# A change to a kernel

A Trainium2 kernel in Tile. Each change is traced through the code before it is run; then its result is given, and at the end why.

## The inputs

From the reference program:

~~~python
D_MODEL = 1024
BATCH = 1
SEQ = 1024
DEPTH = 1
N_META = 16
CHUNK = 64
EPS = 1e-6
HG_HEADS = 4
HG_DIM = 128
HG_WIDTH = HG_HEADS * HG_DIM
GD_HEADS = 4
GD_DK = 128
GD_DV = 128
CONV_W = 4
N_GROUPS = 4
EXPERTS_PER_GROUP = 8
N_EXPERTS = N_GROUPS * EXPERTS_PER_GROUP
TOP_K_FINE = 2
D_FF_EXPERT = 512
MOE_BLOCK = 128
PROJ_SIZES = (HG_WIDTH, HG_WIDTH, HG_WIDTH, HG_WIDTH,
              GD_HEADS * GD_DK, GD_HEADS * GD_DK, GD_HEADS * GD_DV, GD_HEADS * GD_DV,
              GD_HEADS, GD_HEADS, D_MODEL, D_MODEL)
D_PROJ = sum(PROJ_SIZES)
kernel_name = 'hybrid_hgrn2_gdn_hmoe_block'
_drawn_inputs = setup_inputs
def setup_inputs(seed: int = 0) -> dict:
    key = jax.random.key(seed)
    ks = jax.random.split(key, 24)
    f32 = jnp.float32
    nrm = lambda k, shape, scale: jax.random.normal(k, shape, f32) * scale
    dt = jnp.exp(jax.random.uniform(ks[7], (DEPTH, GD_HEADS), f32, math.log(1e-3), math.log(1e-1)))
    return {
        'x': nrm(ks[0], (BATCH, SEQ, D_MODEL), 1.0),
        'meta_tokens': nrm(ks[1], (N_META, D_MODEL), 1.0),
        'hg_lb_logits': nrm(ks[2], (DEPTH + 1, HG_WIDTH), 0.5),
        'norm_mix_g': 1.0 + nrm(ks[3], (DEPTH, D_MODEL), 0.01),
        'w_in': nrm(ks[4], (DEPTH, D_MODEL, D_PROJ), D_MODEL ** -0.5),
        'gd_conv_w': nrm(ks[5], (DEPTH, CONV_W, 2 * GD_HEADS * GD_DK + GD_HEADS * GD_DV), CONV_W ** -0.5),
        'gd_A_log': jnp.log(jax.random.uniform(ks[6], (DEPTH, GD_HEADS), f32, 1.0, 16.0)),
        'gd_dt_bias': dt + jnp.log(-jnp.expm1(-dt)),
        'hg_norm_g': 1.0 + nrm(ks[8], (DEPTH, HG_DIM), 0.01),
        'gd_norm_g': 1.0 + nrm(ks[9], (DEPTH, GD_DV), 0.01),
        'hg_up': nrm(ks[10], (DEPTH, HG_WIDTH, D_MODEL), HG_WIDTH ** -0.5),
        'gd_up': nrm(ks[11], (DEPTH, GD_HEADS * GD_DV, D_MODEL), (GD_HEADS * GD_DV) ** -0.5),
        'w_out': nrm(ks[12], (DEPTH, D_MODEL, D_MODEL), D_MODEL ** -0.5),
        'norm_ffn_g': 1.0 + nrm(ks[13], (DEPTH, D_MODEL), 0.01),
        'router_group_w': nrm(ks[14], (DEPTH, D_MODEL, N_GROUPS), D_MODEL ** -0.5),
        'router_group_b': nrm(ks[15], (DEPTH, N_GROUPS), 0.01),
        'router_expert_w': nrm(ks[16], (DEPTH, D_MODEL, N_EXPERTS), D_MODEL ** -0.5),
        'router_expert_b': nrm(ks[17], (DEPTH, N_EXPERTS), 0.01),
        'w_gate': nrm(ks[18], (DEPTH, N_EXPERTS, D_MODEL, D_FF_EXPERT), D_MODEL ** -0.5),
        'w_up': nrm(ks[19], (DEPTH, N_EXPERTS, D_MODEL, D_FF_EXPERT), D_MODEL ** -0.5),
        'w_down': nrm(ks[20], (DEPTH, N_EXPERTS, D_FF_EXPERT, D_MODEL), D_FF_EXPERT ** -0.5),
        'final_norm_g': 1.0 + nrm(ks[21], (D_MODEL,), 0.01),
    }
def setup_inputs(seed=0):
    import zlib
    import numpy as np
    out = dict(_drawn_inputs(seed))
    spreads = {}
    factors = {'norm_mix_g': 13.736,
     'hg_norm_g': 37.228,
     'gd_norm_g': 31.992,
     'router_group_b': 64.0,
     'router_expert_b': 32.584,
     'final_norm_g': 30.106,
     'norm_ffn_g': 8.0,
     'router_group_w': 3.304,
     'router_expert_w': 3.322,
     'w_gate': 3.111,
     'w_up': 2.895,
     'w_down': 2.9}
    for name, (base, spread) in spreads.items():
        noise = np.random.default_rng([zlib.crc32(name.encode()), seed]).standard_normal(out[name].shape)
        drawn = base * np.exp(spread * noise) if base else spread * noise
        out[name] = jnp.asarray(drawn.astype(out[name].dtype))
    for name, factor in factors.items():
        out[name] = (out[name] * factor).astype(out[name].dtype)
    return out
~~~

## The kernel

This version passes the check below. Parts that the changes do not touch are left out, as marked.

~~~python
import math
from contextlib import ExitStack
import concourse.bass as bass
import concourse.tile as tile
from concourse import mybir
from concourse.masks import make_identity
from concourse._compat import with_exitstack
F32 = mybir.dt.float32
F32R = mybir.dt.float32r
I32 = mybir.dt.int32
I8 = mybir.dt.int8
AF = mybir.ActivationFunctionType
ALU = mybir.AluOpType
AX = mybir.AxisListType
PSUM = bass.MemoryType.PSUM
DRAM = bass.MemoryType.DRAM
P = 128
SEQ = 1024
NM = 16
T = SEQ + NM
D = 1024
KD = D // P
NH = 4
NC = SEQ // P
# ... lines 25 to 27 left out
def block_kernel(ctx, tc, x, meta_tokens, hg_lb_logits, norm_mix_g, w_in, gd_conv_w, gd_A_log, gd_dt_bias,
# ... lines 29 to 33 left out
    V = nc.vector
    x2 = x[0]
    w_in2 = w_in[0]
    const = ctx.enter_context(tc.tile_pool(name="const", bufs=1))
# ... lines 38 to 41 left out
    dr = ctx.enter_context(tc.tile_pool(name="dr", bufs=1, space=DRAM))
# ... lines 43 to 48 left out
    def split(hi, lo, src, eng=V):
        act(out=hi, in_=src, func=AF.Copy)
        return eng.tensor_tensor(out=lo, in0=src, in1=hi.bitcast(F32), op=ALU.subtract)
    def rowbc(ap, n):
        return bass.AP(tensor=ap.tensor, offset=ap.offset, ap=[[0, P], [1, n]])
# ... lines 54 to 65 left out
    mix = ctx.enter_context(tc.tile_pool(name="mix", bufs=1, side="right"))
    wp = ctx.enter_context(tc.tile_pool(name="wp", bufs=2, side="right"))
# ... lines 68 to 71 left out
    with tc.tile_pool(name="vw", bufs=1, side="right") as vw:
        gmix = vw.tile([P, D], F32, name="gmix")
        vws = []
        def vload(j):
            wr = vw.tile([P, KD, 260], F32, name="vwr", tag="vwr", bufs=2)
# ... lines 77 to 79 left out
            wh = vw.tile([P, KD, 260], F32R, name=f"vwh{j}")
            wl = vw.tile([P, KD, 260], F32R, name=f"vwl{j}")
# ... lines 82 to 84 left out
        for c in chunks:
# ... lines 86 to 89 left out
            src = meta_tokens if c == 0 else x2[(c - 1) * P:c * P]
# ... lines 91 to 110 left out
        for c in chunks:
# ... lines 112 to 114 left out
            for j in range(2):
                wh, wl = vws[j]
# ... lines 117 to 131 left out
        V.tensor_scalar(pq, pi, 31, None, op0=ALU.bitwise_and)
# ... lines 133 to 148 left out
        V.tensor_tensor(mf, af, cf, op=ALU.mult)
# ... lines 150 to 161 left out
        V.tensor_scalar(idb, jf, pf, None, op0=ALU.is_equal)
# ... lines 163 to 171 left out
    cols = const.tile([P, 72], F32, name="cols")
# ... lines 173 to 175 left out
    V.tensor_tensor(lmax, l0, l1, op=ALU.max)
# ... lines 177 to 189 left out
    V.tensor_scalar(lbb, lb, 0.5, 0.5, op0=ALU.mult, op1=ALU.add)
    hgg, gdg = cols[:, 56:57], cols[:, 57:58]
# ... lines 192 to 194 left out
    nc.sync.dma_start(out=dtb, in_=rowbc(gd_dt_bias, NH))
    negA = cb.tile([P, NH], F32, name="negA")
    pexp(negA, alog)
# ... lines 198 to 205 stand in the diff
    NT = SEQ // CB
    NB = NBB + NX
    BIG = 1.0e6
    def iota(name, n, base=0, step=1, cm=0):
        a = const.tile([P, n], I32, name=name + "i", tag="iotai")
# ... lines 211 to 215 left out
    io128 = iota("io128", P)
    iox = iota("iox", NX)
    thr = iota("thr", NT, base=CB, step=CB)
# ... lines 219 to 222 left out
    V.tensor_scalar(tri, io128, pid, None, op0=ALU.is_gt)
# ... lines 224 to 229 left out
        return bass.AP(tensor=a.tensor, offset=a.offset, ap=[[P, P], [CS, NC], [1, P]])
    def by_block(a):
        return bass.AP(tensor=a.tensor, offset=a.offset, ap=[[16 * P + 16, 64], [P, 16], [1, 16]])
# ... lines 233 to 236 left out
    h2_dr = dr.tile([SEQ + 1, D], F32, name="h2_dr")
# ... lines 238 to 241 left out
    def proj(col, blocks, evac):
        wr = wp.tile([P, KD, P], F32, name="wr", tag="wr", bufs=2)
        nc.sync.dma_start(out=wr, in_=w_in_v[:, :, col:col + P])
        wh = wp.tile([P, KD, P], F32R, name="wh", tag="wh")
        wl = wp.tile([P, KD, P], F32R, name="wl", tag="wl")
        lo = split(wh, wl, wr)
        for t0, n in blocks:
            ps = pj()
            for k in range(KD):
# ... lines 251 to 253 left out
                last = nc.tensor.matmul(ps[:, :n], wl[:, k], a, start=False, stop=(k == KD - 1))
# ... lines 255 to 264 left out
    def rs_(name, shape, bufs=2):
# ... lines 266 to 270 left out
    def headout(ops, bias, gcol, gate, dst):
# ... lines 272 to 284 left out
        lo, last = yield
# ... lines 286 to 299 left out
    def spill(dst, func, scale=1.0):
# ... lines 301 to 312 left out
    def gdn(h, lo):
# ... lines 314 to 357 left out
        V.tensor_reduce(out=ssk[0:NM, 0:1], in_=sqm, op=ALU.add, axis=AX.X)
# ... lines 359 to 368 left out
        V.tensor_scalar(ssk, ssk, EPS, None, op0=ALU.add)
# ... lines 370 to 394 left out
        nn, at = dg, dt_
        for q in range(4):
            p_ = pr("pkk")
            for c in range(2):
                cc = q * 2 + c
                nc.tensor.matmul(p_[:, c * 256:(c + 1) * 256], kq[:, cc, 0, :],
                                 kq[:, cc].rearrange("p a t -> p (a t)"), start=True, stop=True,
                                 skip_group_check=True)
# ... lines 403 to 413 left out
        V.memset(bass.AP(tensor=xb.tensor, offset=xb.offset, ap=[list(xb.ap[0]), [17, 16]]), 1.0)
# ... lines 415 to 421 left out
        for src, dst in ((xb, xx_dr[j]), (tb, t_dr[j])):
# ... lines 423 to 429 left out
        lo, after = yield
# ... lines 431 to 453 left out
        for m in (32, 64):
            nj = 64 // m
            for q in range(2):
# ... lines 457 to 468 left out
                for c in range(4):
                    for jj in range(nj):
# ... lines 471 to 474 left out
                        if m == 32:
                            nc.tensor.matmul(c3(pt)[r, c, l], xrr, y3[r, c, l], start=True, stop=True,
                                             skip_group_check=True)
# ... lines 478 to 519 left out
    def hgrn(h, lo):
# ... lines 521 to 535 left out
        off = 0
# ... lines 537 to 560 left out
        def blocks(n, of):
            ps = pr("hps")
            for c in range(NC):
                for b in range(4):
                    g = slice(c * P + b * 32, c * P + b * 32 + 32)
                    nc.tensor.matmul(ps[b * 32:b * 32 + 32, c * n:(c + 1) * n], kr[:, g], of(q[:, g]), start=True, stop=True,
                                     skip_group_check=True)
# ... lines 568 to 572 left out
        off = 0
# ... lines 574 to 648 left out
        V.scalar_tensor_tensor(al2, ga, 0.0, negAb, op0=ALU.max, op1=ALU.mult)
# ... lines 650 to 692 left out
        los.append([f() for f in todo[i]])
# ... lines 694 to 704 left out
    first = [0]
# ... lines 706 to 719 left out
    if "oa" in dbg:
        for kind, h in heads:
            nm, t_ = ("ob", ob_dr) if kind == "g" else ("oa", oa_dr)
# ... lines 723 to 726 left out
    hf_dr = dr.tile([SEQ + 1, D], F32, name="hf_dr")
    lg = const.tile([P, NC, 36], F32, name="lg")
    rp = ctx.enter_context(tc.tile_pool(name="rp", bufs=1))
    rawp = ctx.enter_context(tc.tile_pool(name="rawp", bufs=1))
# ... lines 731 to 733 left out
    def r_(name, shape, dt=F32):
        return rp.tile(shape, dt, name=name)
    def bc(a, shape):
        return a.to_broadcast(shape)
    GROUPS = ((0, 4), (4, 7), (7, 8))
    NA = 2 * NC
    ohe = r_("ohe", [P, 2, NC, NE])
    moh = r_("moh", [P, NC, NE], F32R)
# ... lines 742 to 747 stand in the diff
        V.tensor_reduce(out=mx, in_=vals, op=ALU.max, axis=AX.X)
        V.tensor_tensor(hot, vals, bc(mx[:, :, None], [P, HC, n]), op=ALU.is_equal)
        V.scalar_tensor_tensor(hot, hot, -100.0, bc(io128[:, None, 0:n], [P, HC, n]), op0=ALU.mult, op1=ALU.add)
        ix = r_(name + "ix", [P, HC])
        V.tensor_reduce(out=ix, in_=hot, op=ALU.min, axis=AX.X)
        V.tensor_tensor(hot, bc(ix[:, :, None], [P, HC, n]), bc(iom[:, None, 0:n], [P, HC, n]), op=ALU.is_equal)
# ... lines 754 to 773 stand in the diff
        l1 = first_max("s1" + h, sel, NE, ohe[:, 0, cs])
        V.scalar_tensor_tensor(sel, ohe[:, 0, cs], -2.0e30, sel, op0=ALU.mult, op1=ALU.add)
        l2 = first_max("s2" + h, sel, NE, ohe[:, 1, cs])
        V.tensor_tensor(ohb1.rearrange("p (a c) e -> p a c e", a=2)[:, :, cs], ohe[:, :, cs],
                        bc(tok1[:, None, cs, None], [P, 2, HC, NE]), op=ALU.mult)
        last = V.tensor_tensor(moh[:, cs], ohe[:, 0, cs], ohe[:, 1, cs], op=ALU.add)
        with tc.issue_after(last.ins):
            gd = r_("gd" + h, [P, HC, 4])
            V.tensor_tensor(gd, lgh[:, :, 0:4], bc(gmx[:, :, None], [P, HC, 4]), op=ALU.subtract)
            ge = r_("ge" + h, [P, HC, 4])
            pexp(ge.rearrange("p c g -> p (c g)"), gd.rearrange("p c g -> p (c g)"))
            d2 = r_("d2" + h, [P, HC])
# ... lines 786 to 788 left out
    off = r_("off", [P, NC + 1, NE])
    pos = r_("pos", [P, 2, NC])
    ohts = []
    f2 = lambda a: a.rearrange("p a c -> p (a c)")
    def place(c0, c1):
        HC, cs = c1 - c0, slice(c0, c1)
        if c0 == 0:
            ohts.extend(rp.tile([P, NC, P], F32R, name=f"oht{a}", tag=f"ohs{a}") for a in range(2))
        oht = ohts
        prk = pr("prk")
        mohf = moh[:, cs].rearrange("p c e -> p (c e)")
        nc.tensor.matmul(prk[:, 128:128 + HC * NE], ones, mohf, start=True, stop=True, skip_group_check=True)
# ... lines 801 to 806 stand in the diff
        rank = r_("rank" + str(c0), [P, HC, NE])
        V.tensor_tensor(rank, prk[:, 0:HC * NE].rearrange("p (c e) -> p c e", c=HC), off[:, cs], op=ALU.add)
        t4 = rp.tile([P, 2, HC, NE], F32, name="t4", tag="t4")
        V.tensor_tensor(t4, ohe[:, :, cs], bc(rank[:, None], [P, 2, HC, NE]), op=ALU.mult)
        V.tensor_reduce(out=pos[:, :, cs], in_=t4, op=ALU.add, axis=AX.X)
# ... lines 812 to 818 stand in the diff
    nc.sync.dma_start(out=gffn, in_=rowbc(norm_ffn_g, D))
    nc.sync.dma_start(out=hf_dr[0:1], in_=gffn[0:1])
    nc.sync.dma_start(out=h2_dr[0:1], in_=gffn[0:1])
    wrt = tl.tile([P, KD, 36], F32, name="wrt")
    nc.sync.dma_start(out=wrt[:, :, 0:4], in_=router_group_w[0].rearrange("(k p) n -> p k n", p=P))
    nc.sync.dma_start(out=wrt[:, :, 4:36], in_=router_expert_w[0].rearrange("(k p) n -> p k n", p=P))
    V.tensor_tensor(wrt, wrt, cols[:, 64:72, None].to_broadcast([P, KD, 36]), op=ALU.mult)
    brt = tl.tile([P, 36], F32, name="brt")
    nc.sync.dma_start(out=brt[:, 0:4], in_=rowbc(router_group_b, 4))
    nc.sync.dma_start(out=brt[:, 4:36], in_=rowbc(router_expert_b, 32))
    def bo(name, shape):
        return tl.tile(shape, F32R, name=name, tag="bo", bufs=2)
    def w3(load):
        wr = wp.tile([P, 8, P], F32, name="uw", tag="wr", bufs=2)
        load(wr)
        wh = wp.tile([P, 8, P], F32R, name="uwh", tag="wh")
        wl = wp.tile([P, 8, P], F32R, name="uwl", tag="wl")
        split(wh, wl, wr)
        return wh, wl
    def transposed(h2, hT, k0, k1):
        ps = pr("phT")
        for k in range(k0, k1):
            nc.tensor.transpose(out=ps[:, (k - k0) * P:(k - k0 + 1) * P], in_=h2[:, k * P:(k + 1) * P], identity=ident)
        act(out=hT[:, k0:k1], in_=c3(ps)[:, 0:k1 - k0], func=AF.Copy)
    D3 = 3 * D // 4
    def begin(h2):
        hT = wp.tile([P, KD, P], F32, name="hT", tag="wl")
        transposed(h2, hT, 0, 4)
        transposed(h2, hT, 4, 6)
        hf = wp.tile([P, D], F32, name="hff", tag="wh")
        ss = tl.tile([P, 2], F32, name="ss2", tag="ss2", bufs=2)
        act(out=hf[:, 0:D3], in_=h2[:, 0:D3], func=AF.Square, accum_out=ss[:, 0:1])
        V.tensor_scalar(ss[:, 0:1], ss[:, 0:1], 1.0 / D, EPS, op0=ALU.mult, op1=ALU.add)
        return hT, hf, ss
    def finish(cc, h2, hT, hf, ss):
# ... lines 854 to 867 stand in the diff
            nc.gpsimd.tensor_tensor(hf, hf, gffn, op=ALU.mult)
        else:
            V.scalar_tensor_tensor(hf, h2, rs, gffn, op0=ALU.mult, op1=ALU.mult)
        nc.sync.dma_start(out=hf_dr[ts], in_=hf)
        nc.sync.dma_start(out=h2_dr[ts], in_=h2)
    def routed(c0, c1):
        ges.append(choose(c0, c1))
        place(c0, c1)
    for hv in range(2):
        hs = slice(hv * H, (hv + 1) * H)
        if hv == 0:
            old = [rp.tile([P, 2, H], F32, name=f"old{a}", tag=f"ohs{a}") for a in range(2)]
        oh = rawp.tile([P, 8, H], F32R, name="oh", tag="oh")
        tgs = rawp.tile([P, 4, H], F32, name="tgs", tag="tg")
        ol = bo("ol", [P, 8, H])
        for k in range(8):
            t_ = wp.tile([P, H], F32, name="old", tag="st", bufs=3) if hv else old[k % 2][:, k // 2 % 2]
            nc.sync.dma_start(out=t_, in_=(oa_dr if k < 4 else ob_dr)[k % 4][:, hs])
            split(oh[:, k], ol[:, k], t_)
        mm = [mix.tile([P, 8, H], F32R, name=f"mm{g}", tag=f"xh{g}") for g in range(2)]
        for n in range(8):
# ... lines 889 to 892 left out
            wh, wl = w3(ldu)
# ... lines 894 to 914 left out
        for q in range(4):
            wo = bo("wo", [P, 2, 8, 256])
            for g in range(2):
                wr = wp.tile([P, 8, P], F32, name="wor", tag="wr", bufs=2)
                cs = slice(q * 256 + g * P, q * 256 + (g + 1) * P)
                nc.sync.dma_start(out=wr, in_=wo_v[:, :, cs])
                split(wo[:, 0, :, g * P:(g + 1) * P], wo[:, 1, :, g * P:(g + 1) * P], wr)
            qs = slice(q * 256, (q + 1) * 256)
            for c in range(4):
                ts = slice(c * P, (c + 1) * P)
# ... lines 925 to 932 left out
                if q == 3:
                    if c > 0:
                        finish(*pend)
                    if hv and c == 3:
                        ges.append(choose(*GROUPS[1]))
                    pend = (hv * 4 + c, h2s[c]) + begun
# ... lines 939 to 964 stand in the diff
    ohx = r_("ohx", [P, NE])
    nohx = r_("nohx", [P, NE])
    ktmp = r_("ktmp", [P, NE])
    kcol = r_("kcol", [P, 1])
    def pick(after):
        with tc.issue_after(after.ins):
            V.tensor_scalar(key[:, ND:], keys[:, ND:], float(-NE), None, op0=ALU.add)
            V.scalar_tensor_tensor(key[:, 0:ND], off[:, NC, 0:ND], float(NE), keys[:, 0:ND], op0=ALU.mult, op1=ALU.add)
            V.tensor_tensor(ktmp, key, ident[:, 0:NE], op=ALU.mult)
            V.tensor_reduce(out=kcol, in_=ktmp, op=ALU.add, axis=AX.X)
            V.tensor_scalar(ktmp, key, kcol, None, op0=ALU.is_gt)
            V.tensor_reduce(out=rank, in_=ktmp, op=ALU.add, axis=AX.X)
            V.tensor_scalar(perm, io128[0:NE, 0:NE], rank[0:NE], None, op0=ALU.is_equal)
            ps = pr("prk2")
            nc.tensor.matmul(ps[0:1, 0:NE], pid[0:NE], perm, start=True, stop=True, skip_group_check=True)
            V.tensor_copy(pei, ps[0:1, 0:NE])
            V.tensor_copy(pef, ps[0:1, 0:NE])
# ... lines 982 to 1002 stand in the diff
        with tc.issue_after(after.ins):
            for (c0, c1), ge in zip(GROUPS, ges):
                cs = slice(c0, c1)
                gs = r_("gs" + str(c0), [P, c1 - c0])
                V.tensor_reduce(out=gs, in_=ge, op=ALU.add, axis=AX.X)
                V.scalar_tensor_tensor(gs, wts[:, 1, cs], 1.0, gs, op0=ALU.add, op1=ALU.mult)
                V.reciprocal(wts[:, 0, cs], gs)
                V.tensor_tensor(wts[:, 1, cs], wts[:, 1, cs], wts[:, 0, cs], op=ALU.mult)
            V.tensor_copy(wtp[:, 0], wtf)
            V.tensor_tensor(wtp[:, 1], wtf, wtp[:, 0].bitcast(F32), op=ALU.subtract)
# ... lines 1013 to 1023 stand in the diff
        V.tensor_scalar(kcol, rank, float(ND) - 0.5, float(CB - CL), op0=ALU.is_lt, op1=ALU.mult)
        V.scalar_tensor_tensor(kcol, rank, float(NF) - 0.5, kcol, op0=ALU.is_gt, op1=ALU.mult)
        dsh = r_("dsh", [NE, NE], F32R)
        V.tensor_scalar(dsh, ident[0:NE, 0:NE], kcol[0:NE], None, op0=ALU.mult)
        psh = pr("psh")
# ... lines 1029 to 1041 stand in the diff
        V.tensor_reduce(out=nx, in_=gtx, op=ALU.add, axis=AX.X)
        zne = ktmp
        V.tensor_tensor(zne, nx, ohx, op=ALU.mult)
        xb = r_("xb", [P, 1])
        V.tensor_reduce(out=xb, in_=zne, op=ALU.add, axis=AX.X)
        V.tensor_scalar(xb, xb, 1.0, None, op0=ALU.max)
        V.tensor_tensor(nx, nx, zne, op=ALU.subtract)
        V.memset(zne, 0.0)
        xend = r_("xend", [P, NE])
        V.tensor_tensor_scan(xend, nx, zne, 0.0, op0=ALU.add, op1=ALU.add)
        V.tensor_scalar(xend, xend, xb, None, op0=ALU.add)
        xst = r_("xst", [P, NE])
        V.tensor_tensor(xst, xend, nx, op=ALU.subtract)
        V.tensor_tensor(xst, xst, nohx, op=ALU.mult)
        exs = r_("exs", [P, 2, NC])
        for a in range(2):
            t8 = rp.tile([P, NC, NE], F32, name="t8", tag="t4")
            V.tensor_tensor(t8, ohe[:, a], bc(xst[:, None, :], [P, NC, NE]), op=ALU.mult)
# ... lines 1060 to 1063 left out
        V.tensor_reduce(out=pb, in_=gt2, op=ALU.add, axis=AX.X)
        slot = r_("slot", [P, NA])
        V.scalar_tensor_tensor(slot, pb, -float(CB), posf, op0=ALU.mult, op1=ALU.add)
        blk = r_("blk", [P, NA])
        V.tensor_tensor(blk, pb, f2(exs), op=ALU.add)
        V.scalar_tensor_tensor(blk, pb, 0.0, blk, op0=ALU.is_gt, op1=ALU.mult)
# ... lines 1070 to 1075 left out
        V.tensor_tensor(ohc[:, :, 0:NX].rearrange("p (a c) b -> p a c b", a=2), ohb.rearrange("p (a c) b -> p a c b", a=2),
                        bc(tok1[:, None, :, None], [P, 2, NC, NX]), op=ALU.mult)
        for a in range(2):
            V.tensor_tensor(ohc[:, :, (a + 1) * NX:(a + 2) * NX], ohb, bc(wtp[:, a, :, None].bitcast(F32), [P, NA, NX]), op=ALU.mult)
        po = spread(oht, ohc, 3 * NX)
        rows(po[:, 0:NX], S1)
        V.tensor_copy(wsl[:, S1], po[:, NX:2 * NX])
        V.tensor_tensor(wsl[:, S1], wsl[:, S1], po[:, 2 * NX:], op=ALU.add)
        gt3 = rp.tile([1, NX, NE], F32, name="gt3", tag="ohb1")
        V.tensor_tensor(gt3, bc(xend[0:1, None, :], [1, NX, NE]), bc(iox[0:1, :, None], [1, NX, NE]), op=ALU.is_le)
        xe = r_("xe", [1, NX])
        V.tensor_reduce(out=xe, in_=gt3, op=ALU.add, axis=AX.X)
# ... lines 1088 to 1090 left out
        V.tensor_scalar(xei, xe, float(NE - 1), None, op0=ALU.min)
        V.tensor_scalar(nxi[:, 0:1], xend[0:1, NE - 1:NE], -1.0, 0.0, op0=ALU.add, op1=ALU.max)
        V.tensor_scalar(nxi[:, 1:2], xend[0:1, NE - 1:NE], 1.0, None, op0=ALU.is_gt)
    wg_e = w_gate[0].rearrange("e (p k) f -> e p (k f)", p=P)
# ... lines 1095 to 1104 stand in the diff
        nc.gpsimd.memset(xg, 0.0)
    raws = []
# ... lines 1107 to 1116 stand in the diff
    hxp = c3(hxp)
    hT = mo.tile([P, 2, 4, CB], F32R, name="hT")
    turn = {"h": 0, "l": 0, "x": 0, "p": 0, "y": 0}
    def next_(key, n):
        turn[key] += 1
# ... lines 1122 to 1127 stand in the diff
        ring.append(ring.pop(0))
# ... lines 1129 to 1150 stand in the diff
        xgv = xg.rearrange("t (p k) -> t k p", k=KD)
        for g in range(2):
            ps = pr("pxg")
            for k in range(4):
                nc.tensor.transpose(out=ps[:, k * P:k * P + CB], in_=xgv[:CB, g * 4 + k],
                                    identity=ident[:CB, :CB])
            last = split(xTh[:, g * 4:g * 4 + 4], xTl[:, g * 4:g * 4 + 4], c3(ps)[:, :, :CB])
        return xTh, xTl, last
    def stage_gu(xTs, load):
        pgu = []
        for j, src in enumerate((wg_e, wu_e)):
            pss = [pr("pgu") if i and j else psp.tile([P, 512], F32, name="pgu", tag="pj") for i in range(len(xTs))]
            for q in range(2):
                wq = wload(load, src, q)
                for k in range(4):
                    kk = q * 4 + k
                    wh, wl = wq[k // 2]
                    s = slice((k % 2) * 512, (k % 2 + 1) * 512)
                    for ps, (xTh, xTl, _) in zip(pss, xTs):
                        nc.tensor.matmul(ps[:CB], xTh[:, kk], wh[:, s], start=(kk == 0), stop=False)
                        nc.tensor.matmul(ps[:CB], xTl[:, kk], wh[:, s], start=False, stop=False)
                        nc.tensor.matmul(ps[:CB], xTh[:, kk], wl[:, s], start=False, stop=(kk == 7))
            pgu.append(pss)
        hhs = []
        for i, (pg, pu) in enumerate(zip(*pgu)):
            act(out=sg[:CB], in_=pg[:CB], func=AF.Silu)
            hh = rp.tile([P, 512], F32, name="mhh1", tag="ohb1") if i else hh0
            V.tensor_tensor(hh[:CB], sg[:CB], pu[:CB], op=ALU.mult)
            hhs.append(hh)
        return hhs
    def stage_h(hhs):
        r = []
        for i, hh in enumerate(hhs):
            hv = hh.rearrange("t (p k) -> t k p", k=4)
            ps = pr("phh")
            for k in range(4):
                nc.tensor.transpose(out=ps[:, k * P:k * P + CB], in_=hv[:CB, k], identity=ident[:CB, :CB])
            if i:
                hx = rp.tile([P, 2, 4, CB], F32R, name="hx", tag="ohs1")
            else:
                hx = hT
            hTh, hTl = hx[:, 0], hx[:, 1]
            split(hTh, hTl, c3(ps)[:, :, :CB])
            r.append((hTh, hTl))
        return r
    def stage2(cols, load, hTs):
        pys = [[pr("pyd")[:CB] for _ in range(2)] for _ in hTs]
        for q in range(2):
            wq = wload(load, wd_e, q)
            for k in range(2):
                kk = q * 2 + k
                wh, wl = wq[k]
                for py, (hTh, hTl) in zip(pys, hTs):
                    for g in range(2):
                        s = slice(g * 512, (g + 1) * 512)
                        nc.tensor.matmul(py[g], hTh[:, kk], wh[:, s], start=(kk == 0), stop=False)
                        nc.tensor.matmul(py[g], hTl[:, kk], wh[:, s], start=False, stop=False)
                        nc.tensor.matmul(py[g], hTh[:, kk], wl[:, s], start=False, stop=(kk == 3))
        for py, (ridx, wcol) in zip(pys, cols or ()):
            yt = yts[next_("y", 2)]
            for g in range(2):
# ... lines 1212 to 1218 stand in the diff
        for g in range(2):
            ps = pr("pxg")
            for k in range(4):
                nc.tensor.transpose(out=ps[:, k * P:(k + 1) * P], in_=xgv[:, g * 4 + k], identity=ident)
            if g:
                V.tensor_copy(xT[:, 4:8], c3(ps))
            else:
                act(out=xT[:, 0:4], in_=c3(ps), func=AF.Copy)
        return xT
    def pair_mm(ps, lhsT, ws, s, start, stop):
        for hs, w in zip(HALVES, ws):
            nc.tensor.matmul(ps[hs], lhsT[:, hs], w[2][:, s], start=start, stop=stop, skip_group_check=True)
    def pair_gu(xT, loads):
        pgu = []
# ... lines 1233 to 1239 stand in the diff
            pgu.append(ps)
        act(out=sg, in_=pgu[0], func=AF.Silu)
        V.tensor_tensor(hh0, sg, pgu[1], op=ALU.mult)
# ... lines 1243 to 1245 left out
        ps = pr("phh")
        for k in range(4):
            nc.tensor.transpose(out=ps[:, k * P:(k + 1) * P], in_=hv[:, k], identity=ident)
        act(out=hxp, in_=c3(ps), func=AF.Copy)
        return hxp
# ... lines 1251 to 1257 stand in the diff
                    pair_mm(py[g], hx[:, kk], ws, slice(k * 1024 + g * 512, k * 1024 + (g + 1) * 512), kk == 0, kk == 3)
        if cols is not None:
# ... lines 1260 to 1271 stand in the diff
            nc.sync.dma_start(out=wr, in_=src[e][:, o:o + w])
        return ld
    def by_index(ix):
        er = nc.values_load(ix, engines=[mybir.EngineType.SP], min_val=0, max_val=NE - 1)
# ... lines 1276 to 1282 stand in the diff
        a, b = (NF * c // (NPR - 1) for c in (c, c + 1))
        steps += [(NF + c,)] + full[a:b]
# ... lines 1285 to 1297 stand in the diff
            if i == XG:
# ... lines 1299 to 1319 stand in the diff
            down(*pend)
# ... lines 1321 to 1339 stand in the diff
    FS = 768
    gfin = xgs[1]
# ... lines 1342 to 1348 stand in the diff
    V.tensor_copy(rowf, lridx)
    rowc = mo.tile([P, NC], F32, name="rowc")
    V.tensor_scalar(rowc, chunk0, rowf, -1.0, op0=ALU.subtract, op1=ALU.mult)
    def h2load(c):
        nc.sync.dma_start(out=accs[c][0], in_=h2_dr[1 + c * P:1 + (c + 1) * P])
    def normout(c):
# ... lines 1355 to 1360 left out
        last = V.scalar_tensor_tensor(acc[1][:, 0:FS], acc[0][:, 0:FS], rs, gfin[:, 0:FS], op0=ALU.mult, op1=ALU.mult)
# ... lines 1362 to 1364 left out
        return last
    (pyl,) = down(pend[0], None, *pend[2:])
    yh, yl = whs[next_("h", len(whs))], wls[next_("l", len(wls))]
    ohl = whs[next_("h", len(whs))].rearrange("p (c t) -> p c t", c=NC)
    V.tensor_tensor(ohl, bc(io128[:, None, :], [P, NC, P]), bc(rowc[:, :, None], [P, NC, P]), op=ALU.is_equal)
    for c in range(NC):
        h2load(c)
    for g in range(2):
        s = slice(g * 512, (g + 1) * 512)
        act(out=yh[:LN, s], in_=pyl[g][:LN], func=AF.Copy, scale=lwcol[:LN])
        V.scalar_tensor_tensor(yl[:LN, s], pyl[g][:LN], lwcol[:LN], yh[:LN, s].bitcast(F32), op0=ALU.mult, op1=ALU.subtract)
    for c in range(NC):
        for g in range(2):
            s = slice(g * 512, (g + 1) * 512)
            ps = pr("pfin")
            nc.tensor.matmul(ps, ohl[:LN, c], yh[:LN, s], start=True, stop=False)
            nc.tensor.matmul(ps, ohl[:LN, c], yl[:LN, s], start=False, stop=True)
            V.tensor_tensor(accs[c][0][:, s], accs[c][0][:, s], ps, op=ALU.add)
        last = normout(c)
# ... lines 1384 to 1393 stand in the diff
            V.tensor_copy(gi[:, 0:1], tabi[:, bass.ds(i + NBB + 1, 1)])
            wc = mo.tile([P, 1], F32, name="ovw")
            V.tensor_copy(wc, wsl[:, bass.ds(i + NBB + 1, 1)])
# ... lines 1397 to 1404 stand in the diff
_INS = ['x', 'meta_tokens', 'hg_lb_logits', 'norm_mix_g', 'w_in', 'gd_conv_w', 'gd_A_log', 'gd_dt_bias',
        'hg_norm_g', 'gd_norm_g', 'hg_up', 'gd_up', 'w_out', 'norm_ffn_g', 'router_group_w', 'router_group_b',
        'router_expert_w', 'router_expert_b', 'w_gate', 'w_up', 'w_down', 'final_norm_g']
_OUTS = [((1, 1024, 1024), 'float32')]
def kernel(**inputs):
# ... lines 1410 to 1414 left out
    for name in _INS:
        a = _np.ascontiguousarray(inputs[name])
        arrays[f"in_{name}_dram"] = a
        args.append(nc.dram_tensor(f"in_{name}_dram", a.shape, mybir.dt.from_np(a.dtype), kind="ExternalInput").ap())
    for i, (shape, dtype) in enumerate(_OUTS):
        dt = mybir.dt.from_np(_np.dtype(dtype))
        args.append(nc.dram_tensor(f"out_{i}_dram", shape, dt, kind="ExternalOutput").ap())
# ... lines 1422 to 1426 left out
~~~

## The check

Each version is built for the chip and then run in the instruction-level simulator with its race detector on. The run must end, and the outputs must be finite and agree with the reference within bounds. A version can fail by a data race, a semaphore race, a deadlock, NaN or inf, wrong values, a read of memory that it has not written, or a refusal by the build. The simulator fills memory that was never written with NaN and refuses most reads of bytes that still belong to an earlier tile. Tile gives a tile its slot at its first write; tiles of one tag take their slots in the order in which the code first writes them, while other ready work may be reordered; a deadlock over slots is found when the kernel is built.

## Change 1, to the kernel above

~~~diff
--- before.py
+++ after.py
@@ -198,8 +198,8 @@
     V.tensor_scalar(negA, negA, -1.0, None, op0=ALU.mult)
     NE, NX, CB = 32, 24, 112
     CL = P // 2
-    ND = NE - 3
-    NF = 11
+    ND = NE - 2
+    NF = 12
     NPR = (ND - NF) // 2
     NW = NF + NPR
     NBB = NW + NE - ND
@@ -742,6 +742,8 @@
     wts = r_("wts", [P, 2, NC])
     iom = r_("iom", [P, NE])
     V.tensor_scalar(iom, io128[:, 0:NE], -100.0, None, op0=ALU.add)
+    mbig = r_("mbig", [P, 4])
+    V.memset(mbig, -1.0e30)
     def first_max(name, vals, n, hot):
         HC = vals.shape[1]
         mx = r_(name + "mx", [P, HC])
@@ -754,20 +756,19 @@
         return mx
     ohb1 = rp.tile([P, NA, NE], F32R, name="ohb1", tag="ohb1")
     ohef = ohe.rearrange("p a c e -> p (a c) e")
-    def spread(oh, dst, n, ps=None, groups=GROUPS):
+    def spread(oh, dst, n, ps=None, groups=GROUPS, first=True, last=True):
         ps = pr("ptb") if ps is None else ps
-        for g in groups:
-            for a in range(2):
-                for c in range(*g):
-                    nc.tensor.matmul(ps[:, 0:n], oh[a][:, c], dst[:, a * NC + c],
-                                     start=(a == 0 and c == 0), stop=(a == 1 and c == NC - 1))
+        ac = [(a, c) for g in groups for a in range(2) for c in range(*g)]
+        for i, (a, c) in enumerate(ac):
+            nc.tensor.matmul(ps[:, 0:n], oh[a][:, c], dst[:, a * NC + c], start=first and i == 0,
+                             stop=last and i == len(ac) - 1)
         return ps[:, 0:n]
     def choose(c0, c1):
         h, HC, cs = str(c0), c1 - c0, slice(c0, c1)
         lgh = lg[:, cs]
         goh = r_("goh" + h, [P, HC, 4])
         gmx = first_max("g" + h, lgh[:, :, 0:4], 4, goh)
-        V.tensor_scalar(goh, goh, 1.0e30, -1.0e30, op0=ALU.mult, op1=ALU.add)
+        V.scalar_tensor_tensor(goh, goh, 1.0e30, bc(mbig[:, None, :], [P, HC, 4]), op0=ALU.mult, op1=ALU.add)
         sel = rp.tile([P, HC, NE], F32, name="sel", tag="sel")
         V.tensor_tensor(sel.rearrange("p c (g e) -> p c g e", g=4), lgh[:, :, 4:36].rearrange("p c (g e) -> p c g e", g=4),
                         bc(goh[:, :, :, None], [P, HC, 4, 8]), op=ALU.add)
@@ -801,6 +802,7 @@
         nc.tensor.matmul(prk[:, 0:HC * NE], tri, mohf, start=True, stop=True, skip_group_check=True)
         if c0 == 0:
             V.memset(off[:, 0], 0.0)
+            V.memset(off[:, 0, ND:ND + 1], float(CL))
         for c in range(HC):
             V.tensor_tensor(off[:, c0 + c + 1], off[:, c0 + c], prk[:, 128 + c * NE:128 + (c + 1) * NE],
                             op=ALU.add)
@@ -812,7 +814,25 @@
         for a in range(2):
             for c in range(c0, c1):
                 V.tensor_scalar(oht[a][:, c], io128, pos[:, a, c:c + 1], None, op0=ALU.is_equal)
+    n0 = r_("n0", [P, 2])
+    tabi = r_("tabi", [P, NB], I32)
+    tabB = r_("tabB", [P, NBB - NF], I32)
+    V.tensor_scalar(tabB, io128[:, 0:NBB - NF], 0.0, BIG, op0=ALU.mult, op1=ALU.add)
+    wsl = r_("wsl", [P, NB])
+    emp = r_("emp", [P, NB])
+    tab1 = r_("tab1", [P, NE])
+    tabf = r_("tabf", [P, 1])
+    def rows(ps, s):
+        V.tensor_scalar(emp[:, s], ps, 0.0, None, op0=ALU.is_equal)
+        return V.scalar_tensor_tensor(tabi[:, s], emp[:, s], BIG, ps, op0=ALU.mult, op1=ALU.add)
+    def second(a, b):
+        return V.tensor_copy(tabB[CL:P, a - NF:b - NF], tabi[CL:P, a:b])
+    def fixed_rows(t, c):
+        for hs, e in zip(HALVES, (ND + 1, ND)):
+            V.tensor_copy(tabf[hs], t[hs, e:e + 1])
+        return rows(tabf, slice(c, c + 1))
     H = SEQ // 2
+    HALVES = slice(0, CL), slice(CL, P)
     ges = []
     tl = ctx.enter_context(tc.tile_pool(name="tl", bufs=1, side="right"))
     gffn = tl.tile([P, D], F32, name="gffn", tag="gffn")
@@ -854,14 +874,16 @@
         ts = slice(cc * P + 1, (cc + 1) * P + 1)
         pl = pr("plg")
         for k in range(6):
-            nc.tensor.matmul(pl[:, 0:36], hT[:, k], wrt[:, k], start=(k == 0), stop=False)
+            for hs in HALVES:
+                nc.tensor.matmul(pl[hs, 0:36], hT[:, k, hs], wrt[:, k], start=(k == 0), stop=False, skip_group_check=True)
         act(out=hf[:, D3:], in_=h2[:, D3:], func=AF.Square, accum_out=ss[:, 1:2])
         V.tensor_scalar(ss[:, 1:2], ss[:, 1:2], 1.0 / D, ss[:, 0:1], op0=ALU.mult, op1=ALU.add)
         rs = tl.tile([P, 1], F32, name="rs2", tag="rs2", bufs=2)
         nc.gpsimd.tensor_tensor(rs, ss[:, 1:2], mhalf, op=ALU.pow)
         transposed(h2, hT, 6, 8)
         for k in range(6, 8):
-            nc.tensor.matmul(pl[:, 0:36], hT[:, k], wrt[:, k], start=False, stop=(k == 7))
+            for hs in HALVES:
+                nc.tensor.matmul(pl[hs, 0:36], hT[:, k, hs], wrt[:, k], start=False, stop=(k == 7), skip_group_check=True)
         V.scalar_tensor_tensor(lg[:, cc], pl[:, 0:36], rs, brt, op0=ALU.mult, op1=ALU.add)
         if cc == NC - 1:
             act(out=hf, in_=h2, func=AF.Copy, scale=rs)
@@ -939,26 +961,24 @@
         finish(*pend)
         if hv == 0:
             routed(*GROUPS[0])
+            oht = ohts
+            V.tensor_copy(n0, off[:, 4, ND:])
+            V.tensor_copy(off[:, 4, ND:], off[:, 0, ND:])
+            ptb = spread(oht, ohb1, NE, groups=GROUPS[:1])
+            V.tensor_copy(tab1, ptb)
+            fixed_rows(tab1, NW)
+            second(NW, NW + 1)
     place(*GROUPS[1])
     ptb = pr("ptb")
-    oht = ohts
-    spread(oht, ohb1, NE, ptb, GROUPS[:2])
+    spread(oht, ohb1, NE, ptb, GROUPS[1:2], last=False)
     routed(*GROUPS[2])
-    spread(oht, ohb1, NE, ptb, GROUPS[2:])
-    tabi = r_("tabi", [P, NB], I32)
-    wsl = r_("wsl", [P, NB])
-    emp = r_("emp", [P, NB])
-    def rows(ps, s):
-        V.tensor_scalar(emp[:, s], ps, 0.0, None, op0=ALU.is_equal)
-        return V.scalar_tensor_tensor(tabi[:, s], emp[:, s], BIG, ps, op0=ALU.mult, op1=ALU.add)
+    spread(oht, ohb1, NE, ptb, GROUPS[2:], first=False)
     wtf, posf = f2(wts), f2(pos)
     S1 = slice(NBB, NB)
-    tabbed = rows(ptb[:, ND:NE], slice(NW, NBB))
-    tab1 = r_("tab1", [P, NE])
-    V.tensor_copy(tab1, ptb[:, 0:NE])
+    tabbed = fixed_rows(ptb, NW + 1)
+    V.tensor_tensor(tab1, tab1, ptb[:, 0:NE], op=ALU.add)
     pei = r_("pei", [1, NE], I32)
     pef = r_("pef", [1, NE])
-    rowb = r_("rowb", [CL, NPR], I32)
     perm = r_("perm", [NE, NE])
     rank = r_("rankc", [P, 1])
     key = r_("key", [P, NE])
@@ -982,21 +1002,18 @@
             V.tensor_reduce(out=kcol, in_=key, op=ALU.max, axis=AX.X)
             V.tensor_scalar(ohx, key, kcol, None, op0=ALU.is_equal)
             V.tensor_scalar(nohx, ohx, -1.0, 1.0, op0=ALU.mult, op1=ALU.add)
-            t = ranked(tab1)
-            rows(t[:, 0:NW], slice(0, NW))
-            V.tensor_scalar(ktmp[0:CL, 0:NPR], t[0:CL, NW:], 0.0, None, op0=ALU.is_equal)
-            return V.scalar_tensor_tensor(rowb, ktmp[0:CL, 0:NPR], BIG, t[0:CL, NW:], op0=ALU.mult, op1=ALU.add)
+            rows(ranked(tab1), slice(0, NW))
+            return second(NF, NBB)
     def ranked(t):
         ps = pr("prt")
         nc.tensor.transpose(out=ps[0:NE, 0:P], in_=t, identity=ident)
         tT = rp.tile([NE, P], F32, name="tT", tag="sel")
         V.tensor_copy(tT, ps[0:NE, 0:P])
-        o = ps[:, 256:256 + NW + NPR]
+        o = ps[:, 256:256 + NW]
         nc.tensor.matmul(o[:, 0:NF], tT, perm[:, 0:NF], start=True, stop=True, skip_group_check=True)
         for b in range(2):
             nc.tensor.matmul(o[b * CL:(b + 1) * CL, NF:NW], tT[:, 0:CL], perm[:, NF + b * NPR:NF + (b + 1) * NPR],
                              start=True, stop=True, skip_group_check=True)
-        nc.tensor.matmul(o[0:CL, NW:], tT[:, 0:CL], perm[:, NF + NPR:ND], start=True, stop=True, skip_group_check=True)
         return o
     wtp = r_("wtp", [P, 2, NA], F32R)
     def weigh(after):
@@ -1013,11 +1030,15 @@
             ohw = rp.tile([P, NA, 2, NE], F32R, name="ohw", tag="ohb1")
             for a in range(2):
                 V.tensor_tensor(ohw[:, :, a], ohef, bc(wtp[:, a, :, None].bitcast(F32), [P, NA, NE]), op=ALU.mult)
-            pw = spread(oht, ohw.rearrange("p a b e -> p a (b e)"), 2 * NE)
-            V.tensor_copy(tab1, pw[:, 0:NE])
-            V.tensor_tensor(tab1, tab1, pw[:, NE:], op=ALU.add)
-            V.tensor_copy(wsl[:, NW:NBB], tab1[:, ND:NE])
-            V.tensor_copy(wsl[:, 0:NW], ranked(tab1)[:, 0:NW])
+            for i, g in enumerate((GROUPS[:1], GROUPS[1:])):
+                pw = spread(oht, ohw.rearrange("p a b e -> p a (b e)"), 2 * NE, groups=g)
+                t = ktmp if i else tab1
+                V.tensor_copy(t, pw[:, 0:NE])
+                V.tensor_tensor(t, t, pw[:, NE:], op=ALU.add)
+                for hs, e in zip(HALVES, (ND + 1, ND)):
+                    V.tensor_copy(wsl[hs, NW + i:NW + i + 1], t[hs, e:e + 1])
+            V.tensor_tensor(tab1, tab1, ktmp, op=ALU.add)
+            V.tensor_copy(wsl[:, 0:NW], ranked(tab1))
     xei = r_("xei", [1, NX], I32)
     nxi = r_("nxi", [1, 2], I32)
     def overflow():
@@ -1029,13 +1050,25 @@
         nc.tensor.matmul(psh[:, 0:NE], ones[0:NE], dsh, start=True, stop=True)
         shf = r_("shf", [P, NE])
         V.tensor_copy(shf, psh[:, 0:NE])
+        V.memset(shf[:, ND:ND + 1], float(CB - P))
+        V.memset(shf[:, ND + 1:], float(CB - CL))
         V.tensor_tensor(off[:, NC], off[:, NC], shf, op=ALU.add)
+        V.tensor_tensor(n0, n0, shf[:, ND:], op=ALU.add)
+        V.tensor_scalar(n0, n0, -float(CB), 0.0, op0=ALU.add, op1=ALU.max)
+        V.tensor_scalar(off[:, NC, ND:], off[:, NC, ND:], float(CB), None, op0=ALU.max)
+        V.tensor_tensor(off[:, NC, ND:], off[:, NC, ND:], n0, op=ALU.add)
         psx = r_("psx", [P, 2, NC])
         for a in range(2):
             t8 = rp.tile([P, NC, NE], F32, name="t8", tag="t4")
             V.tensor_tensor(t8, ohe[:, a], bc(shf[:, None, :], [P, NC, NE]), op=ALU.mult)
             V.tensor_reduce(out=psx[:, a], in_=t8, op=ALU.add, axis=AX.X)
         V.tensor_tensor(pos, pos, psx, op=ALU.add)
+        for a in range(2):
+            t8 = rp.tile([P, 4, 2], F32, name="t8", tag="t4")
+            V.tensor_tensor(t8, ohe[:, a, 4:, ND:], bc(n0[:, None, :], [P, 4, 2]), op=ALU.mult)
+            V.tensor_reduce(out=psx[:, a, 4:], in_=t8, op=ALU.add, axis=AX.X)
+        V.scalar_tensor_tensor(psx[:, :, 4:], pos[:, :, 4:], float(CB), psx[:, :, 4:], op0=ALU.is_ge, op1=ALU.mult)
+        V.tensor_tensor(pos[:, :, 4:], pos[:, :, 4:], psx[:, :, 4:], op=ALU.add)
         gtx = r_("gtx", [P, NE, NT])
         V.tensor_tensor(gtx, bc(off[:, NC, :, None], [P, NE, NT]), bc(thr[:, None, :], [P, NE, NT]), op=ALU.is_gt)
         nx = r_("nx", [P, NE])
@@ -1095,10 +1128,10 @@
     wu_e = w_up[0].rearrange("e (p k) f -> e p (k f)", p=P)
     wd_e = w_down[0].rearrange("e (p k) f -> e p (k f)", p=P)
     mo = ctx.enter_context(tc.tile_pool(name="mo", bufs=1))
-    XB, RMIN, NFETCH = 2, 4, 6 * NE
+    XB, RMIN, NFETCH, NR = 2, 4, 6 * NE, 12
     XG = 6
     LA = 1
-    nraw, nuse, early = [0], [0], []
+    nraw, kept = [0], {}
     h4 = [tl.tile([P, D], F32, name=f"h4{i}", tag="h2", bufs=4) for i in range(4)]
     xgs, yts = h4[:XB], h4[XB:]
     for xg in xgs:
@@ -1107,10 +1140,14 @@
     for pool, tag, n, b in ((mix, "xl", 4, 1), (rawp, "tg", 1, 1), (rawp, "oh", 2, 1), (tl, "bo", 2, 2), (mix, "xh0", 2, 1)):
         t_ = pool.tile([P, n, 2048], F32, name="raw" + tag, tag=tag, bufs=b)
         raws += [[t_[:, i, 0:1024], t_[:, i, 1024:], t_[:, i]] for i in range(n)]
-    sx = mix.tile([P, 4, 1024], F32R, name="sx", tag="xh1")
-    whs = [sx[:, i] for i in range(2)] + [wp.tile([P, 1024], F32R, name=f"mwh{i}", tag="wh") for i in range(2)]
-    wls = [sx[:, i + 2] for i in range(2)] + [wp.tile([P, 1024], F32R, name=f"mwl{i}", tag="wl") for i in range(2)]
-    wls.append(tl.tile([P, 1024], F32R, name="mwl4", tag="gffn"))
+    t_ = mix.tile([P, 2048], F32, name="rawxx", tag="xh1")
+    raws.append([t_[:, 0:1024], t_[:, 1024:], t_])
+    whs, wls = [], []
+    def split_tiles():
+        sx = mix.tile([P, 4, 1024], F32R, name="sx", tag="xh1")
+        whs.extend([sx[:, i] for i in range(2)] + [wp.tile([P, 1024], F32R, name=f"mwh{i}", tag="wh") for i in range(2)])
+        wls.extend([sx[:, i + 2] for i in range(2)] + [wp.tile([P, 1024], F32R, name=f"mwl{i}", tag="wl") for i in range(2)])
+        wls.append(tl.tile([P, 1024], F32R, name="mwl4", tag="gffn"))
     xTs = tl.tile([P, 2, 2, KD, CB], F32R, name="xTs", tag="bo", bufs=2)
     xTp = [wp.tile([P, KD, P], F32, name=f"xTp{i}", tag="wr", bufs=2) for i in range(2)]
     sg, hh0, hxp = (wp.tile([P, 512], F32, name="msg" + str(i), tag="st", bufs=3) for i in range(3))
@@ -1122,6 +1159,8 @@
         return (turn[key] - 1) % n
     ring = list(range(len(raws)))
     def fetch(load, src, q):
+        if nraw[0] == NR:
+            ring.remove(NR - 1)
         if nraw[0] >= NFETCH - 12 and nraw[0] % 3 == 0 and len(ring) > RMIN:
             ring.pop(0)
         wr = raws[ring[0]]
@@ -1129,22 +1168,20 @@
         nraw[0] += 1
         load(wr[2], src, q * 2048, 2048)
         return wr
-    def raw(load, src, q):
-        nuse[0] += 1
-        return early.pop(0) if early else fetch(load, src, q)
     def wload(load, src, q):
-        wr = raw(load, src, q)
+        wr = fetch(load, src, q)
+        if not whs:
+            split_tiles()
         r = []
         for g in range(2):
             wh, wl = whs[next_("h", len(whs))], wls[next_("l", len(wls))]
-            with tc.issue_after(tabbed.ins) if nuse[0] <= 6 else ExitStack():
-                split(wh, wl, wr[g])
+            split(wh, wl, wr[g])
             r.append((wh, wl))
         return r
-    def gather(xg, gidx, n=CB):
-        nc.gpsimd.indirect_dma_start(out=xg[:n], out_offset=None, in_=hf_dr,
+    def gather(xg, gidx, n=CB, m=SEQ):
+        nc.gpsimd.indirect_dma_start(out=xg[:n], out_offset=None, in_=hf_dr[0:m + 1],
                                      in_offset=bass.IndirectOffsetOnAxis(ap=gidx[:n], axis=0),
-                                     bounds_check=SEQ, oob_is_err=False)
+                                     bounds_check=m, oob_is_err=False)
     def stage_x(xg):
         i = next_("x", 2)
         xTh, xTl = xTs[:, i, 0], xTs[:, i, 1]
@@ -1212,7 +1249,6 @@
                 act(out=yt[:CB, g * 512:(g + 1) * 512], in_=py[g], func=AF.Copy, scale=wcol[:CB])
             scatter(yt, ridx)
         return pys
-    HALVES = slice(0, CL), slice(CL, P)
     def pair_x(xg):
         xT = xTp[next_("p", 2)]
         xgv = xg.rearrange("t (p k) -> t k p", k=KD)
@@ -1233,7 +1269,7 @@
         for src in (wg_e, wu_e):
             ps = psp.tile([P, 512], F32, name="pgu", tag="pj")
             for q in range(2):
-                ws = [raw(load, src, q) for load in loads]
+                ws = loads(src, q)
                 for k in range(4):
                     kk = q * 4 + k
                     pair_mm(ps, xT[:, kk], ws, slice(k * 512, (k + 1) * 512), kk == 0, kk == 7)
@@ -1251,7 +1287,7 @@
     def pair_down(cols, loads, hx):
         py = [pr("pyd") for _ in range(2)]
         for q in range(2):
-            ws = [raw(load, wd_e, q) for load in loads]
+            ws = loads(wd_e, q)
             for k in range(2):
                 kk = q * 2 + k
                 for g in range(2):
@@ -1260,12 +1296,12 @@
             yt = yts[next_("y", 2)]
             act(out=yt[:, 0:512], in_=py[0], func=AF.Copy, scale=cols[0][1])
             V.tensor_scalar(yt[:, 512:], py[1], cols[0][1], None, op0=ALU.mult)
-            scatter(yt, cols[0][0], P)
+            scatter(yt, cols[0][0])
         return [py]
-    def scatter(yt, ridx, n=CB):
-        for r, ix in [(slice(0, n), ridx)] if n == CB else zip(HALVES, ridx):
-            nc.gpsimd.indirect_dma_start(out=h2_dr, out_offset=bass.IndirectOffsetOnAxis(ap=ix[0:r.stop - r.start], axis=0),
-                                         in_=yt[r], in_offset=None, bounds_check=SEQ, oob_is_err=False,
+    def scatter(yt, ridx):
+        for ix, n in ridx:
+            nc.gpsimd.indirect_dma_start(out=h2_dr, out_offset=bass.IndirectOffsetOnAxis(ap=ix[0:n], axis=0),
+                                         in_=yt[0:n], in_offset=None, bounds_check=SEQ, oob_is_err=False,
                                          compute_op=ALU.add)
     def by_expert(e):
         def ld(wr, src, o, w):
@@ -1276,7 +1312,7 @@
         def ld(wr, src, o, w):
             nc.sync.dma_start(out=wr, in_=src[bass.ds(er, 1)][0][:, o:o + w])
         return ld
-    steps = [(c,) for c in range(NBB - 1, NW - 1, -1)]
+    steps = [(NW,), (NW + 1,)]
     full = [(c, NBB) if c == 0 else (c,) for c in range(NF)]
     full = full[2:8] + full[0:2] + full[8:]
     for c in range(NPR):
@@ -1285,13 +1321,22 @@
     gq = [(n, c) for n, cs in enumerate(steps) for c in cs]
     got = []
     def paired(n):
-        return NF <= steps[n][0] < NW
+        return steps[n][0] >= NF
     def weights(n):
         c = steps[n][0]
         if c >= NW:
-            return by_expert(c - NW + ND)
+            loads = [by_expert(NE - 1), by_expert(ND)]
+            def both(src, q):
+                k = (src.tensor.name, q)
+                if k not in kept:
+                    kept[k] = [fetch(load, src, q) for load in loads]
+                return kept[k]
+            return both
         ix = lambda r: by_index(pei[:, r:r + 1])
-        return [ix(c), ix(c + NPR)] if paired(n) else ix(c)
+        if paired(n):
+            loads = [ix(c), ix(c + NPR)]
+            return lambda src, q: [fetch(load, src, q) for load in loads]
+        return ix(c)
     def ahead(m):
         while len(got) < len(gq) and gq[len(got)][0] <= m:
             i, (n, c) = len(got), gq[len(got)]
@@ -1299,21 +1344,19 @@
                 xgs.append(rp.tile([P, D], F32, name="xg2", tag="ohs0"))
                 nc.gpsimd.memset(xgs[2], 0.0)
             xg = xgs[i % 2] if i < XG else xgs[(i - XG + 2) % 3]
-            gather(xg, tabi[:, c:c + 1], P if paired(n) else CB)
+            gather(xg, tabi[:, c:c + 1], P if paired(n) else CB, H if c == NW else SEQ)
             got.append(xg)
     def gathered(n):
         ahead(n)
         if paired(n):
             return pair_x(*[got[i] for i in range(len(gq)) if gq[i][0] == n])
         return [stage_x(got[i]) for i in range(len(gq)) if gq[i][0] == n]
-    for e, srcs in ((0, (wg_e, wu_e)), (1, (wg_e, wu_e)), (0, (wd_e,)), (2, (wg_e, wu_e))):
-        early += [(weights(e), src, q) for src in srcs for q in range(2)]
-    early = [fetch(*a) for a in early[:len(raws)]]
+    def places(c, n):
+        return [(tabi[:, c:c + 1], CL), (tabB[:, c - NF:c - NF + 1], P)] if paired(n) else [(tabi[:, c:c + 1], CB)]
     def down(n, *a):
         return (pair_down if paired(n) else stage2)(*a)
     pend = None
     xT = gathered(0)
-    first = xT[0][2]
     for n in range(len(steps)):
         load = weights(n)
         if n == len(steps) - 1:
@@ -1321,19 +1364,18 @@
             pend = None
         hh = (pair_gu if paired(n) else stage_gu)(xT, load)
         if n == 0:
-            picked = pick(first)
+            picked = pick(tabbed)
+            weigh(picked)
         if n + 1 < len(steps):
             xT = gathered(n + 1)
             ahead(n + 1 + (LA if n >= XG else 0))
         if pend is not None:
             down(*pend)
-        cols_ = [(tabi[:, c:c + 1], wsl[:, c:c + 1]) for c in steps[n]]
-        if paired(n):
-            c = steps[n][0]
-            cols_ = [((tabi[:, c:c + 1], rowb[:, c - NF:c - NF + 1]), wsl[:, c:c + 1])]
+        cols_ = [(places(c, n), wsl[:, c:c + 1]) for c in steps[n]]
         pend = (n, cols_, load, (pair_h if paired(n) else stage_h)(hh))
         if n == 0:
-            weigh(picked)
+            down(*pend)
+            pend = None
         if n == 3:
             with tc.issue_after(picked.ins):
                 overflow()
@@ -1342,7 +1384,7 @@
     nc.sync.dma_start(out=gfin, in_=rowbc(final_norm_g[None, :], D))
     idle = [i for i in range(len(raws)) if i not in ring] + ring
     accs = [raws[i] for i in idle[:NC]]
-    lridxs, lwcol = pend[1][0]
+    lplaces, lwcol = pend[1][0]
     LN = P if paired(len(steps) - 1) else CB
     lridx = tabi[:, steps[-1][0]:steps[-1][0] + 1]
     rowf = mo.tile([P, 1], F32, name="rowf")
@@ -1384,10 +1426,10 @@
     nxo = mo.tile([1, 1], I32, name="nxo")
     with tc.issue_after(last.ins):
         V.tensor_copy(nxo, nxi[:, 1:2])
+    oreg = nc.values_load(nxo, min_val=0, max_val=1)
+    with tc.For_i(0, oreg, 1) as j:
         ylast = xgs[2]
         V.tensor_tensor(ylast[:LN], yh[:LN].bitcast(F32), yl[:LN].bitcast(F32), op=ALU.add)
-    oreg = nc.values_load(nxo, min_val=0, max_val=1)
-    with tc.For_i(0, oreg, 1) as j:
         nreg = nc.values_load(nxi[0:1, 0:1], min_val=0, max_val=NX - 1)
         with tc.For_i(0, nreg, 1) as i:
             gi = mo.tile([P, 1], I32, name="ovi")
@@ -1397,8 +1439,8 @@
             V.memset(xgs[0], 0.0)
             load = by_index(xei[:, bass.ds(i + 1, 1)])
             gather(xgs[0], gi[:, 0:1])
-            stage2([(gi[:, 0:1], wc)], load, stage_h(stage_gu([stage_x(xgs[0])], load)))
-        scatter(ylast, lridxs, LN)
+            stage2([([(gi[:, 0:1], CB)], wc)], load, stage_h(stage_gu([stage_x(xgs[0])], load)))
+        scatter(ylast, lplaces)
         for c in range(NC):
             h2load(c)
             normout(c)
~~~

### Trace

1. Hunks in order, no judgement.
 - Constants: ND 30, NF 12, so NPR 9, NW 21, NBB 23, NB 47.
 - `mbig` replaces an immediate in `choose`; `spread` gets `first`/`last`.
 - `place`: `off[:, 0, 30]` starts at 64.
 - New tiles n0, tabB [P,11], tabf; helpers `second`, `fixed_rows`; HALVES moves up.
 - `finish`: router matmuls split into partition halves of one bank.
 - Group 0 is tabulated after the first half; `ptb` is opened again for groups 1 and 2.
 - `pick`, `ranked`, `weigh`: rowb goes, wsl[:, 21:23] is filled by halves.
 - `overflow`: shifts and n0 for experts 30 and 31.
 - Raw buffers: `rawxx` under mix tag "xh1"; `sx`, same tag, made in `split_tiles`; NR = 12; `early` goes, `kept` comes.
 - gather bound, scatter list, steps, weights, down of step 0 at once.
 - Tail: `lplaces`, `ylast` inside the loop.

2. Are the new names bound before use? `finish` and `fixed_rows` read HALVES when called, and `HALVES = slice(0, CL), slice(CL, P)` stands before the `hv` loop. n0, tabi and tabB stand there too. `oht = ohts` is bound in the hv == 0 branch, after `routed(*GROUPS[0])` has filled the list. Bound.

3. Is `mbig` the same arithmetic? goh is 0 or 1; 1·1e30 − 1e30 = 0 and 0 − 1e30 = −1e30. The [P,HC,4] shape matches and both inputs start at partition 0. Same values.

4. Do the router halves destroy each other's sums? `start=(k == 0)` on pl[0:64] clears quadrants 0 and 1, on pl[64:128] quadrants 2 and 3. The Trainium skill's PSUM page puts the cleared region at bank × written quadrants, so each half keeps its bits. The stationary operand is [128, 64], the output [64, 36]. Sound.

5. Fixed experts. Expert 30 ranks from 64, expert 31 from 0. `zip(HALVES, (ND + 1, ND))` reads column 31 on partitions 0..63 and column 30 on 64..127; weights are `[by_expert(NE - 1), by_expert(ND)]`, the same order. After group 0, n0 saves off[:, 4, 30:], then off[:, 4, 30:] returns to (64, 0), so chunks 4..7 rank afresh. Second half: `spread` over GROUPS[1:2] starts at i == 0 with last=False, and GROUPS[2:] runs with first=False, which is one accumulation. tab1 then sums both tables. Columns 30 and 31 of that sum mix, but `ranked` uses perm[:, 0:30] only, and those two experts have ranks 30 and 31. Harmless.

6. tabB: every element is first set to BIG; `second(21, 22)` fills column 9, `second(12, 23)` fills columns 0..10, partitions 64..127 only. A scatter with ix[0:128] and yt[0:128] therefore skips the lower half, while tabi[0:64] covers that. Written before read.

7. Overflow counts. Expert 30: shift −16, so a place of 128 becomes 112. Expert 31: shift 48, so 64 becomes 112. n0 becomes max(count − 64, 0). off[:, NC] becomes max(., 112) + n0, and late places at or above 112 move up by n0. The first half's overflow gets 112.., the later half's follows directly. Shapes [P,4,2] reduce to [P,4]. Consistent.

8. Gather of step 0: tokens of chunks 0..3 are rows 1..512, `in_=hf_dr[0:m + 1]` is 513 rows, bound 512; empty places hold 1e6 and are skipped. xgs was memset first. Fine.

9. Raw buffers. Entries: 4 + 1 + 2 + 2 + 2 = 11, then `raws.append([t_[:, 0:1024], ...])` makes index 11, so 12 = NR. Step 0 fetches: gate q0 to 0,1; q1 to 2,3; up to 4..7; down q0 to 8,9; q1 to 10,11. Step 1 reads the same buffers through `kept`. At step 2 the next fetch has nraw == 12 and `ring.remove(NR - 1)` leaves 0..10.

10. `split_tiles()` is called at that fetch, and `whs[0]` is `sx[:, 0]`, tag "xh1", in `mix` with bufs=1. rawxx holds that slot, so the first write of sx waits for the release of rawxx. Step 1's down reads raws[11], and it stands later in the code than step 2's `stage_gu`. Is this already a cycle? That down needs hxp from `pair_h` of step 1, wsl from `weigh`, and pr banks. Between the two stand only the pxg tiles of `stage_x` for step 3, whose operands are a gather and the xTs tile, neither depending on sx. Since ready work may be reordered, the down can go ahead of the blocked splits. No cycle from this reader alone.

11. Does anything access rawxx later still? A release depends on all accessors of the tile, so every use of `raws[11]` counts. The tail has `idle = [i for i in range(len(raws)) if i not in ring] + ring` and `accs = [raws[i] for i in idle[:NC]]`. Fetch total: 12 + 12·6 + 9·12 = 192 = NFETCH. Pops occur at nraw 180, 183, 186 and 189, so the ring falls from 11 to 7. Not in the ring: four popped entries and 11, five in all; NC is 8, so idle[:8] holds those five and three of the ring. Index 11 is in accs. Even without any pop, 11 would head the list.

12. Follow it. `h2load(c)` does `nc.sync.dma_start(out=accs[c][0], in_=h2_dr[...])`, a write into rawxx, and the final addition and `normout` use the same tile. So the release of rawxx waits for the tail. h2load reads h2_dr after the scatters of steps 2 onward; those need their matmuls, which need wh from `split`, the first of which is written into sx. sx waits for the release of rawxx. The chain is sx write → release of rawxx → h2load → scatters → stage_gu → sx write. No reordering breaks it, because the h2_dr accesses are true dependencies. Before the change no raw entry lived under "xh1", and sx was its only user at this stage.

13. Could rawxx give its slot up after step 1 and obtain another? It is one tile object, its views are stored in raws, and no new tile() call is made for the tail. The release is computed over all accessors, so it cannot come early; a stale read (G) is not the form this takes.

14. Remaining places. Step 0's immediate down needs wsl[:, 21], which `weigh(picked)` writes beforehand. kept is keyed by tensor name and q, distinct for gate, up and down. `ylast` inside For_i reads yh and yl, not overwritten before. The scatter list for lplaces, a paired step, has two entries covering both halves. Nothing further.

15. Forecast: the numbers and tables hold together, but the tail reuses raws[11], whose slot sx must take at step 2. That cyclic wait is certain on every schedule and is met while building, before any simulated value exists. Deadlock over the "xh1" slot.

Verdict before the run: it deadlocks (chance of passing: 4 in 100).

### Result

The version deadlocked.

~~~text
DeadlockException: Deadlock detected!
Tile xg2_10806 (needed by I-10807, InstMemset from kernel.py::1345) is waiting for a slot of tag 'ohs0' of pool 'rp' (bufs=1); all of that tag's slots are held by oht0_8799.
Tile sx_10351 (needed by I-10357, InstActivation from kernel.py::50) is waiting for a slot of tag 'xh1' of pool 'mix' (bufs=1); all of that tag's slots are held by rawxx_9972.
If the tiles on a line above must be live at the same time, raise bufs= for their tag or give some of them another tag.
  line 1464, in kernel: with tile.TileContext(nc) as tc:
~~~

## Trying a fix

Steps 11 and 12 found it: `sx_10351` waits for tag `xh1` (bufs=1), held by `rawxx_9972`, which `accs` uses. The `xg2_10806` line, with `ohs0` held by `oht0_8799`, likely follows from that block. The repair must keep index 11 out of `idle`.

~~~diff
--- before.py
+++ after.py
@@ -1383,5 +1383,5 @@
     gfin = xgs[1]
     nc.sync.dma_start(out=gfin, in_=rowbc(final_norm_g[None, :], D))
-    idle = [i for i in range(len(raws)) if i not in ring] + ring
+    idle = [i for i in range(NR - 1) if i not in ring] + ring
     accs = [raws[i] for i in idle[:NC]]
     lplaces, lwcol = pend[1][0]
~~~

Without index 11, the last access to `rawxx` is step 1's down, which stands before step 3's `stage_gu`, where `sx` is first written. When `idle` is built, nraw is 188, three entries are popped and eight remain in the ring, so eight accumulators exist; those the last down fetches into are loaded after it in code order. No space is added. The `ohs0` wait should go with the first; a separate fault hidden behind the deadlock is the main risk. Chance of passing: 85 in 100.

The patched version passed the check.

The run confirms that keeping index 11 out of `accs` removes the deadlock; the patched version was not run on a chip. The patch cures the fault for the check and keeps the change. It gives up one overlap: the eighth accumulator is a buffer that the final `down` still reads.

"The repair must keep index 11 out of `idle`" is too strong: out of `idle[:NC]`, by placing it last, would do. The 'ohs0' reading was a guess, borne out as no such wait remains.

## Why change 1 failed

A tile's release depends on all its accessors, in the tail too; this is Tile's documented behaviour, and the message shows the holder. Before the change no raw buffer lived under "xh1", so a tail that took any entry of `raws` could not hold the slot that `sx` needs.

The 'ohs0' wait went too, though the patch touches nothing of that tag.

On a chip. The build stops while the instructions are being ordered, so no program exists and nothing reaches a chip.

The trace in hindsight. The forecast was right. Steps 11 and 12 decided it: `raws[11]` enters `accs`, so `rawxx` is held into the tail. The total of 192 fetches holds. Step 11 is false in the state of the ring when `idle` is formed: the pop at 189 comes in the final `down`, after that line, so the ring then has 8 entries and four indices are outside it, not 7 and five. Index 11 is in `accs` all the same.

Step 10 is false in "`split_tiles()` is called at that fetch": the first `wload` is in steps[3], at nraw 20, since steps[2] is paired and its down comes only after that `stage_gu`. Also false there: the down of steps[1] "stands later in the code than step 2's `stage_gu`"; step 2 runs `pair_gu`, and that down precedes the first `wload`. Step 12 is false in "the scatters of steps 2 onward; those need their matmuls, which need wh": this holds for the unpaired steps alone, the first of which is steps[3]; a paired step multiplies by the raw buffers. Step 15's "at step 2" should be steps[3].

Step 5's ranks 30 and 31 rest partly on left-out lines for `keys`. The trace missed the reported 'ohs0' wait. The passing run of the patched version settles the open doubt of step 10.

To carry over. When a buffer in a reuse list borrows a slot that a later tile needs, find every later selection from that list, including a tail that gathers "idle" entries: one late access that itself depends on the new tile's first write keeps the slot from ever being released.
